# A change to a kernel

A Trainium2 kernel in raw Bass. Each change is traced through the code before it is run; then its result is given, and at the end why.

## The inputs

From the reference program:

~~~python
D_MODEL = 2048
BATCH = 1
SEQ = 512
DEPTH = 1
CHUNK = 64
MEM_LEN = 256
EPS = 1e-6
GDN_HEAD_DIM = 128
GDN_WIDTH = D_MODEL // 2
GDN_HEADS = GDN_WIDTH // GDN_HEAD_DIM
CONV_WIDTH = 4
S5_WIDTH = D_MODEL // 2
S5_GROUP = 16
S5_GROUPS = S5_WIDTH // S5_GROUP
S5_STATE = 64
XA_HEADS = 4
XA_WIDTH = D_MODEL // 2
XA_HEAD_DIM = XA_WIDTH // XA_HEADS
N_BRANCHES = 3
IN_SPLITS = (3 * GDN_WIDTH, GDN_WIDTH, GDN_HEADS, GDN_HEADS, S5_WIDTH, S5_WIDTH, XA_WIDTH, XA_WIDTH, N_BRANCHES * D_MODEL)
kernel_name = 'hybrid_gdn_s5_memxattn_block'
_drawn_inputs = setup_inputs
def setup_inputs(seed: int = 0) -> dict:
    key = jax.random.key(seed)
    ks = jax.random.split(key, 28)
    f32 = jnp.float32
    L, G, P = DEPTH, S5_GROUPS, S5_STATE
    def nrm(k, shape, scale):
        return jax.random.normal(k, shape, f32) * scale
    in_width = sum(IN_SPLITS)
    dt = jnp.exp(jax.random.uniform(ks[6], (L, GDN_HEADS), f32, math.log(1e-3), math.log(1e-1)))
    n_idx = jnp.arange(P, dtype=f32)
    return {
        'x': nrm(ks[0], (BATCH, SEQ, D_MODEL), 1.0),
        'mem': nrm(ks[1], (BATCH, MEM_LEN, D_MODEL), 1.0),
        'norm_g': 1.0 + nrm(ks[2], (L, D_MODEL), 0.02),
        'w_in': nrm(ks[3], (L, D_MODEL, in_width), D_MODEL ** -0.5),
        'conv_w': nrm(ks[4], (L, CONV_WIDTH, 3 * GDN_WIDTH), CONV_WIDTH ** -0.5),
        'gdn_a_log': jnp.log(jax.random.uniform(ks[5], (L, GDN_HEADS), f32, 1.0, 16.0)),
        'gdn_dt_bias': dt + jnp.log(-jnp.expm1(-dt)),
        'gdn_norm_g': 1.0 + nrm(ks[7], (L, GDN_HEAD_DIM), 0.02),
        's5_lambda_re': -0.5 + nrm(ks[8], (L, G, P), 0.01),
        's5_lambda_im': math.pi * n_idx + nrm(ks[9], (L, G, P), 0.01),
        's5_log_dt': jax.random.uniform(ks[10], (L, G), f32, math.log(1e-3), math.log(1e-1)),
        's5_b_re': nrm(ks[11], (L, G, P, S5_GROUP), (2 * S5_GROUP) ** -0.5),
        's5_b_im': nrm(ks[12], (L, G, P, S5_GROUP), (2 * S5_GROUP) ** -0.5),
        's5_c_re': nrm(ks[13], (L, G, S5_GROUP, P), (2 * P) ** -0.5),
        's5_c_im': nrm(ks[14], (L, G, S5_GROUP, P), (2 * P) ** -0.5),
        's5_d': nrm(ks[15], (L, S5_WIDTH), 1.0),
        's5_w_glu': nrm(ks[16], (L, S5_WIDTH, 2 * S5_WIDTH), S5_WIDTH ** -0.5),
        'mem_norm_g': 1.0 + nrm(ks[17], (L, D_MODEL), 0.02),
        'w_kv_mem': nrm(ks[18], (L, D_MODEL, 2 * XA_WIDTH), D_MODEL ** -0.5),
        'w_br_a': nrm(ks[19], (L, GDN_WIDTH, D_MODEL), GDN_WIDTH ** -0.5),
        'w_br_b': nrm(ks[20], (L, S5_WIDTH, D_MODEL), S5_WIDTH ** -0.5),
        'w_br_c': nrm(ks[21], (L, XA_WIDTH, D_MODEL), XA_WIDTH ** -0.5),
        'w_out': nrm(ks[22], (L, D_MODEL, D_MODEL), D_MODEL ** -0.5),
        'final_g': 1.0 + nrm(ks[23], (D_MODEL,), 0.02),
    }
def setup_inputs(seed=0):
    import zlib
    import numpy as np
    out = dict(_drawn_inputs(seed))
    spreads = {}
    factors = {'norm_g': 5.057,
     'gdn_norm_g': 31.615,
     's5_lambda_re': 64.0,
     's5_lambda_im': 64.0,
     's5_log_dt': 64.0,
     's5_b_re': 64.0,
     's5_b_im': 64.0,
     's5_c_re': 64.0,
     's5_c_im': 64.0,
     'mem_norm_g': 8.0,
     'final_g': 8.274}
    for name, (base, spread) in spreads.items():
        noise = np.random.default_rng([zlib.crc32(name.encode()), seed]).standard_normal(out[name].shape)
        drawn = base * np.exp(spread * noise) if base else spread * noise
        out[name] = __import__('jax').numpy.asarray(drawn.astype(out[name].dtype))
    for name, factor in factors.items():
        out[name] = (out[name] * factor).astype(out[name].dtype)
    return out
~~~

## The kernel

This version passes the check below. Parts that the changes do not touch are left out, as marked.

~~~python
from contextlib import ExitStack
import numpy as np
import concourse.bass as bass
from concourse import mybir
F32 = mybir.dt.float32
F32R = mybir.dt.float32r
ALU = mybir.AluOpType
ACT = mybir.ActivationFunctionType
AX_X = mybir.AxisListType.X
P = 128
S = 512
D = 2048
KD = D // P
NT = S // P
W = 1024
KW = W // P
MEM = 256
MT = MEM // P
HEADS = 8
# ... lines 20 to 57 left out
def count(j, first, per):
    return j[0] * per + (first + per * j[1])
def wait(e, s, value):
    if isinstance(value, int) and value <= 0:
        return
    e.wait_ge(s, value)
# ... lines 64 to 69 left out
def build(nc, x, mem, norm_g, w_in, conv_w, a_log, dt_bias, gdn_g, lam_re, lam_im, log_dt, b_re, b_im,
          c_re, c_im, s5_d, w_glu, mem_g, w_kv, w_a, w_b, w_c, w_out, final_g, consts, out):
    with ExitStack() as ctx:
# ... lines 73 to 75 left out
        k.norm_g, k.mem_g, k.gdn_g, k.s5_d, k.final_g = norm_g[0], mem_g[0], gdn_g[0], s5_d[0], final_g
# ... lines 77 to 81 left out
        k.gated_d = [nc.dram_tensor(f"gated_{n}", [W, S], F32, kind="Internal").ap() for n in "cba"]
        k.gates_d = nc.dram_tensor("gates", [3 * D, S], F32, kind="Internal").ap()
# ... lines 84 to 87 left out
        def sems(*names):
            return [ctx.enter_context(nc.semaphore(name)) for name in names]
        k.ps = [ctx.enter_context(nc.psum_tensor(f"bank{n}", [P, S], F32)) for n in range(8)]
        k.uh = sb(ctx, "uh", [KD, S], F32R)
        k.ul = sb(ctx, "ul", [KD, S], F32R)
# ... lines 93 to 106 left out
        k.stat = sb(ctx, "stat", [40])
        k.raw, k.wh, k.wl = [k.raw0, k.raw1], [k.wh0, k.wh1], [k.wl0, k.wl1]
        k.gk = [k.gk0, k.gk1]
        k.mat = {name: k.cst[:, n * P:(n + 1) * P] for n, name in enumerate(MATS)}
        k.col = {name: k.cst[:, C_COL + n:C_COL + n + 1] for n, name in enumerate(COLS)}
# ... lines 112 to 178 left out
            k.mb = sb(area, "mb", [S])
            k.gr = [sb(area, f"gr{q}", [S]) for q in range(4)]
            k.hr = [sb(area, f"hr{q}", [S]) for q in range(4)]
            k.gi0 = sb(area, "gi0", [S])
            k.gi1 = sb(area, "gi1", [S])
            k.pt = sb(area, "pt", [S])
            k.zbs = sb(area, "zbs", [S])
        with ExitStack() as area:
            k.zv0 = sb(area, "zv0", [S])
# ... lines 188 to 194 stand in the diff
                k.gl = sb(b, "gl", [KW, S], F32R)
                with ExitStack() as a:
                    k.gst = sb(a, "gst", [KW, S])
                    k.gates0 = sb(a, "gates0", [2, S])
                    k.gates1 = sb(a, "gates1", [2, S])
                with ExitStack() as a:
                    k.yst = sb(a, "yst", [KW, S])
            with ExitStack() as b:
                k.hrow = sb(b, "hrow", [NT, D])
                k.xr = sb(b, "xr", [NT, S])
                k.fg = sb(b, "fg", [D])
                k.xsq = sb(b, "xsq", [S])
                k.ssq = sb(b, "ssq", [NT, 4])
        k.sp_waits, k.pool_waits, k.w_hi, k.w_lo = \
            sems("sp_waits", "pool_waits", "w_hi", "w_lo")
        k.w_used, k.phase_end = \
            sems("w_used", "phase_end")
        k.w_in_half = sems("w_in0", "w_in1", "w_in2", "w_in3")
        k.cst_in, k.rows_in, k.rows_zero, k.mem_in, k.wba_in = \
            sems("cst_in", "rows_in", "rows_zero", "mem_in", "wba_in")
        k.prm_ps, k.prm, k.ldt_rows, k.x_sq, k.x_root, k.x_scale = \
            sems("prm_ps", "prm", "ldt_rows", "x_sq", "x_root", "x_scale")
        k.x_tr, k.u_hi, k.u_lo, k.link, k.alink = \
            sems("x_tr", "u_hi", "u_lo", "link", "alink")
        k.wba_hi, k.wba_lo, k.ba_ps, k.ba_s, k.ba_tr, k.g_done, k.gsum_ps, k.p_act = \
            sems("wba_hi", "wba_lo", "ba_ps", "ba_s", "ba_tr", "g_done", "gsum_ps", "p_act")
        k.p_dve, = \
            sems("p_dve")
        k.x_in = sems("x_in0", "x_in1", "x_in2", "x_in3")
        k.xa_out, k.xa_vtr, k.xa_v, k.xa_sc, k.xa_max, k.xa_exp = \
            sems("xa_out", "xa_vtr", "xa_v", "xa_sc", "xa_max", "xa_exp")
        k.xa_sum, k.xa_p, k.xa_ptr, k.xa_pt, k.xa_o, k.xa_og = \
            sems("xa_sum", "xa_p", "xa_ptr", "xa_pt", "xa_o", "xa_og")
        k.xa_st0, k.xa_st1 = \
            sems("xa_st0", "xa_st1")
        k.mx_out, k.zb_st, k.pad_zero, k.z_kept = \
            sems("mx_out", "zb_st", "pad_zero", "z_kept")
        k.sliced, k.conv, k.gu, k.silu, k.sq, k.ss = \
            sems("sliced", "conv", "gu", "silu", "sq", "ss")
        k.rsum, k.root, k.er_s, k.dd, k.dec, k.rn = \
            sems("rsum", "root", "er_s", "dd", "dec", "rn")
        k.qk, k.vtr, k.vb_s, k.ktr, k.kb, k.kk = \
            sems("qk", "vtr", "vb_s", "ktr", "kb", "kk")
        k.kq, k.pm, k.lm, k.qkt, k.ltr, k.lt_s = \
            sems("kq", "pm", "lm", "qkt", "ltr", "lt_s")
        k.tu_s, k.lx, k.xm, k.lp, k.tus, k.wt = \
            sems("tu_s", "lx", "xm", "lp", "tus", "wt")
        k.wtn, k.vp, k.vn_s, k.op, k.sp_s, k.st_s = \
            sems("wtn", "vp", "vn_s", "op", "sp_s", "st_s")
        k.osq, k.sso, k.oroot, k.orn, k.og, k.g_st = \
            sems("osq", "sso", "oroot", "orn", "og", "g_st")
        k.s5_in, k.s5_w, k.s5_tr, k.bc_s, k.args, k.tab = \
            sems("s5_in", "s5_w", "s5_tr", "bc_s", "args", "tab")
        k.bu, k.mod, k.dem, k.yp, k.ysum, k.y_st = \
            sems("bu", "mod", "dem", "yp", "ysum", "y_st")
        k.gt_st = sems("gt_st0", "gt_st1")
        k.gt_in = sems("gt_in0", "gt_in1")
        k.y_in, k.y_act, k.y_hi, k.y_lo, k.glu_ps, k.sig = \
            sems("y_in", "y_act", "y_hi", "y_lo", "glu_ps", "sig")
        k.zb_in0, k.zb_in1, k.gv0, k.gv1, k.gb_st0, k.gb_st1 = \
            sems("zb_in0", "zb_in1", "gv0", "gv1", "gb_st0", "gb_st1")
        k.ga_in, k.g_hi, k.g_lo = \
# ... lines 257 to 264 stand in the diff
            k.sp = sp
            sync_program(k, sp)
        @block.gpsimd
        def _(pool):
            pool_program(k, pool)
        @block.scalar
        def _(act):
            scalar_program(k, act)
        @block.vector
        def _(dve):
            vector_program(k, dve)
        @block.tensor
        def _(pe):
            tensor_program(k, pe)
B_XA = 0
B_MIX = B_XA + 8 * XH
PER = 10
B_GT = B_MIX + PER * HEADS
B_GLU = B_GT + KD
B_BR = B_GLU + KW
B_OUT = B_BR + 3 * KW
N_BLOCKS = B_OUT + 16
def end_phase(k, e, n):
    e.drain().then_inc(k.phase_end, 1)
    e.wait_ge(k.phase_end, 4 * n)
def load_halves(k, sp, w0, per, j, sources):
    slot = w0 % 2
    for half, src in enumerate(sources):
        n = src.shape[1]
        wait_apart(k, sp, k.w_used, count(j, 2 * w0 + half - 3, 2 * per))
        dst = k.raw[slot][:, half * 1024:(half + 1) * 1024].rearrange("p (k c) -> p k c", k=n)
        sp.dma_start(dst, src).then_inc(k.w_in_half[2 * slot + half], 16)
def columns(w, c, n=P):
    return w[:, bass.ds(c, n)].rearrange("(k p) c -> p k c", p=P)
def load_fm(k, sp, w0, per, j, w, c):
    v = columns(w, c)
    load_halves(k, sp, w0, per, j, [v[:, 0:8, :], v[:, 8:16, :]])
def load_fm8(k, sp, w0, per, j, w, c, c2):
    load_halves(k, sp, w0, per, j, [columns(w, c), columns(w, c2)])
def load_tm(k, sp, w0, per, j, w, rows, c):
    v = columns(w, c, S)
    load_halves(k, sp, w0, per, j, [v[:, rows:rows + 2, :], v[:, rows + 2:rows + 4, :]])
def split_hi(k, act, w0, per=0, j=(0, 0)):
    slot = w0 % 2
    for half in range(2):
        c = slice(half * 1024, (half + 1) * 1024)
        wait(act, k.w_in_half[2 * slot + half], count(j, 16 * (w0 // 2 + 1), 8 * per))
        wait(act, k.w_used, count(j, 2 * w0 + half - 3, 2 * per))
        act.activation(k.wh[slot][:, c], k.raw[slot][:, c], ACT.Copy).then_inc(k.w_hi, 1)
def split_lo(k, dve, w0, per=0, j=(0, 0)):
    slot = w0 % 2
    for half in range(2):
        c = slice(half * 1024, (half + 1) * 1024)
        wait(dve, k.w_hi, count(j, 2 * w0 + half + 1, 2 * per))
        dve.tensor_tensor(k.wl[slot][:, c], k.raw[slot][:, c], k.wh[slot][:, c].bitcast(F32),
                          ALU.subtract).then_inc(k.w_lo, 1)
def mm3(pe, o, ah, al, bh, bl, start, stop):
    pe.matmul(o, ah, bh, start=start, stop=False)
    pe.matmul(o, ah, bl, start=False, stop=False)
    return pe.matmul(o, al, bh, start=False, stop=stop)
def row_tiles(k, pe, slot, o, tiles, at_tile, acth, actl, n_tiles):
    for n, t in enumerate(tiles):
        a = bass.ts(at_tile + n, P)
        mm = mm3(pe, o, k.wh[slot][:, a], k.wl[slot][:, a], acth[:, t, :], actl[:, t, :],
                 t == 0, t == n_tiles - 1)
    return mm
def eighth(k, pe, w0, per, j, q, acth, actl, n, outs, before):
    slot = w0 % 2
    if q == 0:
        wait(pe, outs, count(j, w0 - before - 1, per))
    if q in (0, 4):
        wait(pe, k.w_lo, count(j, 2 * w0 + q // 4 + 1, 2 * per))
    mm = row_tiles(k, pe, slot, k.ps[slot][:, 0:n], range(2 * q, 2 * q + 2), 2 * q, acth, actl, KD)
    if q in (3, 7):
        mm.then_inc(k.w_used, 1)
def sync_program(k, sp):
# ... lines 341 to 350 left out
    sp.dma_start(k.alog_b[:, :], k.a_log.partition_broadcast(P)).then_inc(k.rows_in, 16)
    sp.dma_start(k.dtb_b[:, :], k.dt_bias.partition_broadcast(P)).then_inc(k.rows_in, 16)
# ... lines 353 to 357 left out
    def attention_loads(j):
        for b, (w, c0) in enumerate(((k.w_kv, 0), (k.w_kv, W), (k.w_in, QC0), (k.w_in, ZC0))):
# ... lines 360 to 364 left out
    with sp.Fori(1, XH) as i:
        attention_loads((i, 0))
    def mixer_loads(j):
        for b, c0 in enumerate(MIX_COLS):
            gate = b in MIX_GATES
            load_fm(k, sp, B_MIX + b, PER, j, k.w_in,
                    count(j, G0 + MIX_GATES.index(b) * P, 4 * P) if gate else count(j, c0, P))
    def s5_loads(j):
        wait_apart(k, sp, k.s5_w, count(j, 0, 13))
        for n, b in enumerate((k.b_re, k.b_im)):
            sp.dma_start(k.braw[:, n, :, :], b[bass.ds(count(j, 0, 8), 8)].rearrange("(q g) s i -> (g s) q i", g=2)).then_inc(k.s5_in, 16)
        for n, c in enumerate((k.c_re, k.c_im)):
            sp.dma_start(k.craw[:, n, :], c[bass.ds(count(j, 0, 8), 8)].rearrange("g i s -> (g i) s")).then_inc(k.s5_in, 16)
# ... lines 378 to 380 left out
    with sp.Fori(1, HEADS) as i:
        mixer_loads((i, 0))
        s5_loads((i, 0))
    with sp.Fori(0, KD // 2) as i:
        for t in range(2):
            load_fm(k, sp, B_GT + t, 2, (i, 0), k.w_in, count((i, 0), G0 + (4 * HEADS + t) * P, 2 * P))
    with sp.Fori(0, KW // 2) as i:
        for t in range(2):
            c = count((i, 0), t * P, 2 * P)
            load_fm8(k, sp, B_GLU + t, 2, (i, 0), k.w_glu, c, c + W)
    for n, br in enumerate(BRANCHES):
        with sp.Fori(0, KD // 4) as i:
            for pair in range(2):
                c = count((i, 0), 2 * pair * P, 4 * P)
                load_fm8(k, sp, B_BR + KW * n + pair, 2, (i, 0), k.branch_w[br], c, c + P)
# ... lines 396 to 401 stand in the diff
BRANCHES = (0, 2, 1)
def pool_program(k, pool):
    pool.memset(k.rows2[:, :], 0.0).then_inc(k.rows_zero, 1)
    end_phase(k, pool, 1)
    def attention_store(j):
        for t in range(2):
            wait_apart(k, pool, k.xa_og, count(j, t + 1, 2))
            pool.dma_start(k.gated_d[0][bass.ds(count(j, t * P, 2 * P), P), :], k.ox[:, t, :]).then_inc([k.xa_st0, k.xa_st1][t], 16)
    with pool.Fori(0, XH) as i:
# ... lines 411 to 413 left out
    end_phase(k, pool, 2)
# ... lines 415 to 417 left out
    def mixer(j, l):
        tcos, tsin, gi = [k.tcos0, k.tcos1], [k.tsin0, k.tsin1], [k.gi0, k.gi1]
        def arguments(q):
# ... lines 421 to 425 left out
            ts, tt = pool.tensor_scalar, pool.tensor_tensor
            ts(k.karg[:, :], k.tvec, hi_, ROUND, ALU.mult, ALU.add).then_inc(k.args, 1)
            ts(k.farg[:, :], k.tvec, hi_, None, ALU.mult).then_inc(k.args, 1)
            wait_apart(k, pool, k.args, n + 1)
            ts(k.karg[:, :], k.karg[:, :], -ROUND, None, ALU.add).then_inc(k.args, 1)
            wait_apart(k, pool, k.args, n + 3)
            tt(k.farg[:, :], k.farg[:, :], k.karg[:, :], ALU.subtract).then_inc(k.args, 1)
            wait_apart(k, pool, k.args, n + 4)
            ts(k.karg[:, :], k.tvec, lo_, None, ALU.mult).then_inc(k.args, 1)
            wait_apart(k, pool, k.args, n + 5)
            tt(k.farg[:, :], k.farg[:, :], k.karg[:, :], ALU.add).then_inc(k.args, 1)
            wait_apart(k, pool, k.args, n + 6)
            ts(k.farg[:, :], k.farg[:, :], 0.4999999, -0.4999999, ALU.min, ALU.max).then_inc(k.args, 1)
        def turn_back(q):
# ... lines 440 to 444 left out
            for o, (c1, c2, op) in ((h, (c, s, ALU.subtract)), (a, (s, c, ALU.add))):
# ... lines 446 to 451 left out
        def masks():
            wait_apart(k, pool, k.dec, count(j, 2, 2))
            pool.tensor_tensor(k.dl[:, :, :], k.dl[:, :, :],
                               k.mat["strict"].unsqueeze(1).to_broadcast([P, NT, P]), ALU.mult).then_inc(k.pm, 1)
            wait_apart(k, pool, k.pm, count(j, 1, 4))
            pool.tensor_tensor(k.dl[:, :, :], k.dl[:, :, :],
                               k.hph[:, 0, :].unsqueeze(2).to_broadcast([P, NT, P]), ALU.mult).then_inc(k.pm, 1)
            pool.tensor_tensor(k.du[:, :, :], k.du[:, :, :],
                               k.mat["upper"].unsqueeze(1).to_broadcast([P, NT, P]), ALU.mult).then_inc(k.pm, 1)
# ... lines 461 to 464 left out
        def store_s5():
            wait_apart(k, pool, k.ysum, count(l, 1, 1))
            pool.dma_start(k.y_d[bass.ds(at(l) * P, P), :], k.ma[:, :]).then_inc(k.y_st, 16)
        def store_head():
            wait_apart(k, pool, k.og, count(l, 2, 2))
            pool.dma_start(k.gated_d[2][bass.ds(at(l) * P, P), :],
# ... lines 471 to 476 left out
    def gate_store(j):
        wait_apart(k, pool, k.mx_out, count(j, M_ZB + 1, PER))
        pool.dma_start(k.zb_d[bass.ds(at(j) * P, P), :], k.zbs[:, :]).then_inc(k.zb_st, 16)
# ... lines 480 to 482 left out
    with pool.Fori(2, HEADS) as i:
# ... lines 484 to 489 left out
    pool.wait_ge(k.g_st, 16 * HEADS)
    end_phase(k, pool, 3)
    pool.dma_start(k.yst[:, :, :], k.y_d.rearrange("(t p) s -> p t s", p=P)).then_inc(k.y_in, 16)
    def glu(j):
        for t in range(2):
            zv, gg = [k.zv0, k.zv1][t], [k.gg0, k.gg1][t]
            row = count(j, t * P, 2 * P)
            wait_apart(k, pool, [k.gv0, k.gv1][t], count(j, 0, 2))
# ... lines 498 to 535 stand in the diff
    pe.wait_ge(k.cst_in, 16)
    pe.wait_ge(k.rows_in, 160)
    pe.wait_ge(k.ldt_rows, 1)
    pe.transpose(ps[4][:, 0:P], k.rows1[:, :], ident).then_inc(k.prm_ps, 1)
    pe.transpose(ps[5][:, 0:P], k.rows2[:, :], ident).then_inc(k.prm_ps, 1)
    for t in range(KD):
        pe.wait_ge(k.x_scale, NT)
        wait(pe, k.u_lo, t - 3)
        for m in range(NT):
# ... lines 545 to 547 left out
    for t in range(KD):
        pe.wait_ge(k.x_scale, NT + MT)
        pe.wait_ge(k.u_lo, KD + t - 3)
# ... lines 551 to 554 left out
        mm = mm3(pe, ps[6][0:16, :], k.wbah[:, t * 16:(t + 1) * 16], k.wbal[:, t * 16:(t + 1) * 16],
                 k.uh[:, t, :], k.ul[:, t, :], t == 0, t == KD - 1)
# ... lines 557 to 559 left out
        mm = pe.transpose(ps[5][:, m * 16:(m + 1) * 16], k.ba_rows[:, m * P:(m + 1) * P], ident[0:16, 0:16])
    mm.then_inc(k.ba_tr, 1)
    end_phase(k, pe, 1)
    def at_big(j, b):
        hl, n = ((k.uh, k.ul), S) if b >= 4 else ((k.mh, k.ml), MEM)
# ... lines 565 to 693 left out
        mm = pe.matmul(ps[6][:, c], k.tu[:, n, :], k.vb[:, n, :], start=True, stop=n == 0)
# ... lines 695 to 705 left out
        mm = pe.matmul(ps[2][:, c], k.vn[:, n, :], k.du[:, n, :], start=True, stop=n == 0)
# ... lines 707 to 803 left out
    with pe.Fori(2, HEADS) as i:
# ... lines 805 to 811 left out
    def glu(j):
        for t in range(2):
            w0 = B_GLU + t
            if isinstance(j[0], int):
                pe.wait_ge(k.mx_out, B_GLU - B_MIX - 1 + t)
            wait(pe, [k.gv0, k.gv1][t], count(j, 0, 2))
            if t == 0:
                pe.wait_ge(k.y_lo, KW)
            wait(pe, k.w_lo, count(j, 2 * w0 + 1, 4))
            row_tiles(k, pe, t, ps[t][:, :], range(KW), 0, k.gh, k.gl, KW).then_inc(k.w_used, 1)
            wait(pe, k.w_lo, count(j, 2 * w0 + 2, 4))
            row_tiles(k, pe, t, ps[2 + t][:, :], range(KW), KW, k.gh, k.gl, KW).then_inc(k.w_used, 1)
# ... lines 824 to 831 stand in the diff
                d = 2 * pair + half
                wait(pe, k.prod, count(j, 16 * n + d - 3, 4))
                wait(pe, k.w_lo, count(j, 2 * w0 + half + 1, 4))
# ... lines 835 to 866 stand in the diff
def scalar_program(k, act):
    ps, col = k.ps, k.col
    done = [0]
    def step(instruction):
        instruction.then_inc(k.alink, 1)
        done[0] += 1
        act.wait_ge(k.alink, done[0])
    act.wait_ge(k.cst_in, 16)
    for m in range(NT):
        act.wait_ge(k.x_in[m], 16)
        step(act.activation(k.junk[:, :], k.xs[:, m, :], ACT.Square, accum_out=k.stat[:, m:m + 1]))
    act.activation(k.stat[:, 8:12], k.stat[:, 0:4], ACT.Sqrt, bias=col["eps"], scale=1 / D).then_inc(k.x_root, 1)
    act.wait_ge(k.mem_in, 16 * MT)
    for m in range(MT):
        step(act.activation(k.junk[:, :], k.xs[:, NT + m, :], ACT.Square, accum_out=k.stat[:, 4 + m:5 + m]))
    act.activation(k.stat[:, 12:14], k.stat[:, 4:6], ACT.Sqrt, bias=col["eps"], scale=1 / D).then_inc(k.x_root, 1)
    act.wait_ge(k.wba_in, 16)
    act.activation(k.wbah[:, :], k.wba[:, :], ACT.Copy).then_inc(k.wba_hi, 1)
    act.wait_ge(k.prm, 2)
    for t, (gain, hi, _, n) in enumerate(normed_tiles(k)):
        act.wait_ge(k.x_tr, t + 1)
        act.activation(hi, ps[t % 4][:, 0:n], ACT.Copy, scale=gain).then_inc(k.u_hi, 1)
    split_hi(k, act, B_XA)
    end_phase(k, act, 1)
    def at_exp(j, m):
        act.wait_ge(k.xa_max, count(j, 2 * m + 2, 8))
        wait(act, k.xa_ptr, count(j, 0, 2))
        act.activation(k.px[:, m, :], ps[4 + m % 2][:, 0:MEM], ACT.Exp, bias=k.stat[:, 24 + m:25 + m],
                       scale=1 / 16, accum_out=k.stat[:, 28 + m:29 + m]).then_inc(k.xa_exp, 1)
    def at_out(j, b):
        act.wait_ge(k.w_used, count(j, 2 * (B_XA + b + 1), 16))
# ... lines 898 to 900 left out
        elif b < 4:
# ... lines 902 to 905 left out
        if b < 4:
            act.activation([k.kt, k.vt][b // 2][:, t, :], o[:, 0:MEM], ACT.Copy).then_inc(k.xa_out, 1)
        else:
            act.activation([k.qx, k.zx][b // 2 - 2][:, t, :], o[:, :], ACT.Copy if b < 6 else ACT.Silu).then_inc(k.xa_out, 1)
    def s5_parameters():
        tp = k.tp
        act.wait_ge(k.prm, 2)
        act.activation(tp[:, 0, :], k.prm2[:, 64:96], ACT.Exp).then_inc(k.p_act, 1)
        act.wait_ge(k.p_dve, 1)
        act.activation(tp[:, 2, :], tp[:, 1, :], ACT.Exp).then_inc(k.p_act, 1)
        act.wait_ge(k.p_dve, 2)
        step(act.activation(tp[:, 4, :], tp[:, 3, :], ACT.Sin, scale=TWO_PI))
        step(act.activation(tp[:, 5, :], tp[:, 3, :], ACT.Abs))
        act.activation(tp[:, 5, :], tp[:, 5, :], ACT.Sin, scale=-TWO_PI, bias=col["quarter"]).then_inc(k.p_act, 1)
    def delta_parameters():
        act.wait_ge(k.ba_tr, 1)
        ba = ps[5][:, 0:NT * 16].rearrange("p (m c) -> p m c", m=NT)
        act.activation(k.hp[:, 0, :, :], ba[:, :, 0:HEADS], ACT.Exp, scale=-1.0).then_inc(k.p_act, 1)
        act.wait_ge(k.p_dve, 3)
        step(act.activation(k.hp[:, 2, :, :], k.hp[:, 1, :, :], ACT.Abs))
        step(act.activation(k.hp[:, 2, :, :], k.hp[:, 2, :, :], ACT.Exp, scale=-1.0))
        act.activation(k.alog_b[:, :], k.alog_b[:, :], ACT.Exp).then_inc(k.p_act, 1)
        act.wait_ge(k.p_dve, 4)
        act.activation(k.hp[:, 2, :, :], k.hp[:, 2, :, :], ACT.Ln).then_inc(k.p_act, 1)
    def summed_decays():
        act.wait_ge(k.gsum_ps, 1)
        act.activation(k.hp[:, 2, :, :], ps[7][:, 0:NT * HEADS].rearrange("p (m h) -> p m h", m=NT), ACT.Exp).then_inc(k.p_act, 1)
# ... lines 933 to 945 left out
    def tile_out(a, b):
        act.wait_ge(k.w_used, count(a, 2 * (B_MIX + b + 1), 2 * PER))
        o = ps[b % 2]
        if b in (M_Q, M_K, M_V):
            n = (M_Q, M_K, M_V).index(b)
            wait(act, k.conv, count(a, 4 * n + 4 - 12, 12))
            act.activation([k.qraw, k.kraw, k.vraw][n][:, 3:3 + S], o[:, :], ACT.Copy).then_inc(k.mx_out, 1)
# ... lines 953 to 958 left out
        elif b == M_XB:
            wait(act, k.ysum, count(a, 0, 1))
            wait(act, k.bu, count(a, 0, 4))
            act.activation(k.xb[:, :], o[:, :], ACT.Copy).then_inc(k.mx_out, 1)
# ... lines 963 to 965 left out
    def gate_store(row, n, o, stored, out):
        wait(act, k.gt_st[n], stored)
# ... lines 968 to 974 left out
    def s5_tables(j, q):
# ... lines 976 to 983 left out
        act.activation(c[:, :], c[:, :], ACT.Sin, scale=-TWO_PI, bias=col["quarter"]).then_inc(k.tab, 1)
    def s5_matrices(j):
        act.wait_ge(k.s5_tr, count(j, 1, 1))
        wait(act, k.yp, count(j, 0, 1))
        act.activation(k.bc[:, :, :], ps[5][:, :].rearrange("p (n c) -> p n c", n=4), ACT.Copy).then_inc(k.bc_s, 1)
# ... lines 989 to 995 left out
    def key_root(j):
        act.wait_ge(k.ss, count(j, 1, 2))
        act.activation(k.rk[:, :], ps[6][:, :], ACT.Sqrt, bias=col["eps"]).then_inc(k.root, 1)
        act.wait_ge(k.rsum, count(j, 1, 1))
        act.activation(k.er[:, :, :], ps[7][:, :].rearrange("p (n c) -> p n c", n=NT), ACT.Exp).then_inc(k.er_s, 1)
    def query_root(j):
        act.wait_ge(k.ss, count(j, 2, 2))
        act.activation(k.rq[:, :], ps[2][:, :], ACT.Sqrt, bias=col["eps128"], scale=float(P)).then_inc(k.root, 1)
    def decays(j):
# ... lines 1005 to 1007 left out
        act.activation(k.dl[:, :, :], k.dl[:, :, :], ACT.Exp, scale=-1.0).then_inc(k.dec, 1)
    def keep_z(j):
        wait(act, k.og, count(j, 0, 2))
        act.activation(k.zk[:, :], k.zs[:, :], ACT.Copy).then_inc(k.z_kept, 1)
    def lower_turned(j):
# ... lines 1013 to 1015 left out
        act.activation(k.lt[:, :, :], ps[6][:, :].rearrange("p (n c) -> p n c", n=NT), ACT.Copy).then_inc(k.lt_s, 1)
    def weights_out(l):
        act.wait_ge(k.wt, count(l, 1, 1))
        act.activation(k.dl[:, :, :], ps[2][:, :].rearrange("p (n c) -> p n c", n=NT), ACT.Copy, scale=-1.0).then_inc(k.wtn, 1)
    def new_values(l, n):
        act.wait_ge(k.vp, count(l, n + 1, 4))
        act.activation(k.vn[:, n, :], ps[6][:, n * P:(n + 1) * P], ACT.Copy).then_inc(k.vn_s, 1)
# ... lines 1023 to 1025 left out
    def output_root(l):
        act.wait_ge(k.sso, count(l, 1, 1))
        act.activation(k.lt[:, :, :], ps[6][:, :].rearrange("p (n c) -> p n c", n=NT), ACT.Sqrt, bias=col["eps"],
                       scale=1 / P).then_inc(k.oroot, 1)
    def mixer(a, j, l, gate=None, blocks=PER):
# ... lines 1031 to 1061 left out
    with act.Fori(2, HEADS) as i:
        mixer((i, 0), (i, -1), (i, -2))
    mixer((HEADS, 0), (HEADS, -1), (HEADS, -2), gate=0)
    mixer((HEADS + 1, 0), None, (HEADS, -1), gate=PER, blocks=2)
    end_phase(k, act, 3)
    split_hi(k, act, B_GT + 13)
    gate_out(12)
    split_hi(k, act, B_GT + 14)
    act.wait_ge(k.y_in, 16)
    for t in range(KW):
        act.activation(k.yst[:, t, :], k.yst[:, t, :], ACT.Gelu_apprx_tanh).then_inc(k.y_act, 1)
    for t in range(KW):
        act.wait_ge(k.y_act, t + 1)
        act.activation(k.gh[:, t, :], k.yst[:, t, :], ACT.Copy).then_inc(k.y_hi, 1)
    gate_out(13)
    split_hi(k, act, B_GT + 15)
    gate_out(14)
    split_hi(k, act, B_GLU)
    gate_out(15)
    def glu(j):
        for t in range(2):
            split_hi(k, act, B_GLU + t + 1, 2, j)
# ... lines 1084 to 1115 stand in the diff
            act.wait_ge(k.h_s, n + 1)
# ... lines 1117 to 1124 stand in the diff
    def step(instruction):
        instruction.then_inc(k.link, 1)
        done[0] += 1
        dve.wait_ge(k.link, done[0])
    tt, ts, stt = dve.tensor_tensor, dve.tensor_scalar, dve.scalar_tensor_tensor
    dve.wait_ge(k.rows_in, 160)
    dve.tensor_copy(k.rows2[64:96, :].rearrange("q (g s) -> q g s", g=2),
                    k.ldt2[64:96, :].unsqueeze(2).to_broadcast([32, 2, NS])).then_inc(k.ldt_rows, 1)
    dve.wait_ge(k.prm_ps, 2)
# ... lines 1134 to 1136 left out
    def scale_rows(first, n, at_root):
        dve.wait_ge(k.x_root, at_root)
        step(dve.reciprocal(stat[:, 16 + first:16 + first + n], stat[:, 8 + first:8 + first + n]))
        for m in range(n):
            ts(k.xs[:, first + m, :], k.xs[:, first + m, :], stat[:, 16 + first + m:17 + first + m], None, ALU.mult).then_inc(k.x_scale, 1)
# ... lines 1142 to 1144 left out
    tt(k.wbal[:, :], k.wba[:, :], k.wbah[:, :].bitcast(F32), ALU.subtract).then_inc(k.wba_lo, 1)
    for t, (gain, hi, lo, n) in enumerate(normed_tiles(k)):
        dve.wait_ge(k.u_hi, t + 1)
        stt(lo, ps[t % 4][:, 0:n], gain, hi.bitcast(F32), ALU.mult, ALU.subtract).then_inc(k.u_lo, 1)
    dve.wait_ge(k.ba_ps, 1)
    dve.tensor_copy(k.ba_rows, ps[6][0:16, :]).then_inc(k.ba_s, 1)
    split_lo(k, dve, B_XA)
    end_phase(k, dve, 1)
    def at_max(j, m):
        dve.wait_ge(k.xa_sc, count(j, m + 1, 4))
        wait(dve, k.xa_exp, count(j, m - 3, 4))
        dve.reduce_max(stat[:, 20 + m:21 + m], ps[4 + m % 2][:, 0:MEM], AX_X).then_inc(k.xa_max, 1)
        dve.wait_ge(k.xa_max, count(j, 2 * m + 1, 8))
        ts(stat[:, 24 + m:25 + m], stat[:, 20 + m:21 + m], -1 / 16, None, ALU.mult).then_inc(k.xa_max, 1)
    def at_norm(j, m):
        dve.wait_ge(k.xa_exp, count(j, m + 1, 4))
        dve.reciprocal(stat[:, 32 + m:33 + m], stat[:, 28 + m:29 + m]).then_inc(k.xa_sum, 1)
        dve.wait_ge(k.xa_sum, count(j, m + 1, 4))
        ts(k.px[:, m, :], k.px[:, m, :], stat[:, 32 + m:33 + m], None, ALU.mult).then_inc(k.xa_p, 1)
# ... lines 1164 to 1173 left out
        elif n in (3, 4):
# ... lines 1175 to 1184 left out
    def s5_angles():
        dve.wait_ge(k.p_act, 1)
        tt(T(1), lr, T(0), ALU.mult).then_inc(k.p_dve, 1)
# ... lines 1188 to 1198 left out
        ts(T(3), T(3), 0.4999999, -0.4999999, ALU.min, ALU.max).then_inc(k.p_dve, 1)
    def s5_factors():
        dve.wait_ge(k.p_act, 3)
# ... lines 1202 to 1214 left out
    def delta_parameters():
        ba = ps[5][:, 0:NT * 16].rearrange("p (m c) -> p m c", m=NT)
        rep = lambda v: v.unsqueeze(1).to_broadcast([P, NT, HEADS])
        dve.wait_ge(k.p_act, 4)
        step(ts(hp[:, 0, :, :], hp[:, 0, :, :], 1.0, None, ALU.add))
        step(dve.reciprocal(hp[:, 0, :, :], hp[:, 0, :, :]))
        tt(hp[:, 1, :, :], ba[:, :, HEADS:16], rep(k.dtb_b[:, :]), ALU.add).then_inc(k.p_dve, 1)
        dve.wait_ge(k.p_act, 5)
        ts(hp[:, 2, :, :], hp[:, 2, :, :], 1.0, None, ALU.add).then_inc(k.p_dve, 1)
        dve.wait_ge(k.p_act, 6)
# ... lines 1225 to 1257 left out
    def s5_matrices(j):
# ... lines 1259 to 1262 left out
        br, bi = k.braw[:, 0, :, :], k.braw[:, 1, :, :]
# ... lines 1264 to 1339 left out
    def level_p(j, l):
        dve.wait_ge(k.lp, count(j, l, 6))
        if l < 6:
            tt(k.tl[:, :, :], k.tl[:, :, :], chunked(ps[6][:, :]), ALU.subtract).then_inc(k.tus, 1)
        tt(k.tu[:, :, :], k.tu[:, :, :], chunked(ps[7][:, :]), ALU.subtract).then_inc(k.tus, 1)
    def state(j, n):
# ... lines 1346 to 1349 left out
        else:
            stt(k.st[:, :], k.st[:, :], k.er[:, n, P - 1:P], ps[7][:, 0:P], ALU.mult, ALU.add).then_inc(k.st_s, 1)
    def gated(j):
        dve.wait_ge(k.oroot, count(j, 1, 1))
        dve.reciprocal(k.tl[:, :, :], k.lt[:, :, :]).then_inc(k.orn, 1)
        dve.wait_ge(k.orn, count(j, 1, 1))
        stt(k.kbg[:, :, :], chunked(ps[2][:, :]), k.prm2[:, 104:105], k.tl[:, :, :], ALU.mult, ALU.mult).then_inc(k.og, 1)
# ... lines 1357 to 1359 left out
    def s5_states(j, q, part):
# ... lines 1361 to 1377 left out
        if part:
            for g in (gr, gi):
                dve.tensor_tensor_scan(g[:, :], k.s5h[:, 0, q:q + 1].to_broadcast([P, S]), g[:, :], 0.0,
                                       ALU.mult, ALU.add).then_inc(k.mod, 1)
    def s5_sum(j):
        dve.wait_ge(k.yp, count(j, 1, 1))
        stt(k.ma[:, :], k.xb[:, :], k.dh[:, 0:1], ps[5][:, :], ALU.mult, ALU.add).then_inc(k.ysum, 1)
# ... lines 1385 to 1418 left out
    with dve.Fori(2, HEADS) as i:
# ... lines 1420 to 1422 left out
    end_phase(k, dve, 3)
    split_lo(k, dve, B_GT + 13)
    split_lo(k, dve, B_GT + 14)
    for t in range(KW):
        dve.wait_ge(k.y_hi, t + 1)
        tt(k.gl[:, t, :], k.yst[:, t, :], k.gh[:, t, :].bitcast(F32), ALU.subtract).then_inc(k.y_lo, 1)
    split_lo(k, dve, B_GT + 15)
    split_lo(k, dve, B_GLU)
    def glu(j):
        for t in range(2):
            gg, zv, gv = [k.gg0, k.gg1][t], [k.zv0, k.zv1][t], [k.gv0, k.gv1][t]
            split_lo(k, dve, B_GLU + t + 1, 2, j)
            dve.wait_ge(k.sig, count(j, t + 1, 2))
            tt(gg[:, :], ps[t][:, :], gg[:, :], ALU.mult).then_inc(gv, 1)
# ... lines 1437 to 1479 stand in the diff
            if m < 3:
                dve.wait_ge(k.o_ps, 3 * c + m + 1)
            else:
# ... lines 1483 to 1495 stand in the diff
def kernel(**inputs):
    import concourse.bacc as _bacc
    from concourse.bass_utils import run_bass_kernel_spmd as _run
    nc = _bacc.Bacc("TRN2", target_bir_lowering=False, num_devices=1)
    arrays, args = {}, []
    for name in _INS + ["consts"]:
        a = constants() if name == "consts" else np.ascontiguousarray(inputs[name])
        arrays[f"in_{name}_dram"] = a
        args.append(nc.dram_tensor(f"in_{name}_dram", a.shape, mybir.dt.from_np(a.dtype), kind="ExternalInput").ap())
    args.append(nc.dram_tensor("out_0_dram", (1, S, D), F32, kind="ExternalOutput").ap())
# ... lines 1506 to 1508 left out
~~~

## The check

Each version is built for the chip and then run in the instruction-level simulator with its race detector on. The run must end, and the outputs must be finite and agree with the reference within bounds. A version can fail by a data race, a semaphore race, a deadlock, NaN or inf, wrong values, a read of memory that it has not written, or a refusal by the build. The simulator fills memory that was never written with NaN and refuses most reads of bytes that still belong to an earlier tile.

## Change 1, to the kernel above

~~~diff
--- before.py
+++ after.py
@@ -188,7 +188,6 @@
             k.zv1 = sb(area, "zv1", [S])
             k.gg0 = sb(area, "gg0", [S])
             k.gg1 = sb(area, "gg1", [S])
-        with ExitStack() as area:
             k.merged = sb(area, "merged", [KD, S])
             with ExitStack() as b:
                 k.gh = sb(b, "gh", [KW, S], F32R)
@@ -257,8 +256,10 @@
             sems("ga_in", "g_hi", "g_lo")
         k.prod, k.mrg, k.m_hi, k.m_lo, k.o_ps, k.xr_in = \
             sems("prod", "mrg", "m_hi", "m_lo", "o_ps", "xr_in")
-        k.fg_in, k.h_s, k.h_sq, k.fin, k.o_st = \
-            sems("fg_in", "h_s", "h_sq", "fin", "o_st")
+        k.fg_in, k.h_s, k.h_sq, k.h_fg, k.o_st = \
+            sems("fg_in", "h_s", "h_sq", "h_fg", "o_st")
+        k.r_sum, k.r_root, k.r_rec, k.fin_a = \
+            sems("r_sum", "r_root", "r_rec", "fin_a")
         block = ctx.enter_context(nc.Block())
         @block.sync
         def _(sp):
@@ -396,6 +397,12 @@
     with sp.Fori(0, 4) as i:
         for kb in range(4):
             load_tm(k, sp, B_OUT + kb, 4, (i, 0), k.w_out, 4 * kb, i * S)
+    for m in range(NT):
+        sp.wait_ge(k.fin_a, m + 1)
+        sp.dma_start(k.out[m * P:(m + 1) * P, 0:W], k.hrow[:, m, 0:W]).then_inc(k.o_st, 16)
+        sp.wait_ge(k.h_fg, 3 * NT + 2 * m + 2)
+        sp.dma_start(k.out[m * P:(m + 1) * P, W:D], k.hrow[:, m, W:D]).then_inc(k.o_st, 16)
+    sp.wait_ge(k.o_st, 16 * 2 * NT)
 MIX_COLS = (Q0, K0, V0, None, ZB0, None, ZA0, None, None, XB0)
 MIX_GATES = (3, 5, 7, 8)
 M_Q, M_K, M_V, M_ZB, M_ZA, M_XB = 0, 1, 2, 4, 6, 9
@@ -498,38 +505,46 @@
             pool.dma_start(zv[:, :], k.zb_d[bass.ds(row, P), :]).then_inc([k.zb_in0, k.zb_in1][t], 16)
             wait_apart(k, pool, [k.gv0, k.gv1][t], count(j, 2, 2))
             pool.dma_start(k.gated_d[1][bass.ds(row, P), :], gg[:, :]).then_inc([k.gb_st0, k.gb_st1][t], 16)
+    def branch_load(n):
+        pool.dma_start(k.gst[:, :, :], k.gated_d[BRANCHES[n]].rearrange("(t p) s -> p t s", p=P)).then_inc(k.ga_in, 16)
+    def gate_load(m):
+        n, pair = m // KW, m % KW
+        row = (2 - BRANCHES[n]) * D + 2 * pair * P
+        pool.dma_start([k.gates0, k.gates1][m % 2][:, :, :], k.gates_d[row:row + 2 * P, :]
+                       .rearrange("(t p) s -> p t s", p=P)).then_inc(k.gt_in[m % 2], 16)
     glu((0, 0))
     pool.wait_ge(k.y_lo, KW)
-    pool.dma_start(k.gst[:, :, :], k.gated_d[0].rearrange("(t p) s -> p t s", p=P)).then_inc(k.ga_in, 16)
-    with pool.Fori(1, KW // 2) as i:
-        glu((i, 0))
-    pool.wait_ge(k.gb_st0, 8 * KW)
-    pool.wait_ge(k.gb_st1, 8 * KW)
-    end_phase(k, pool, 4)
-    for n, br in enumerate(BRANCHES):
-        if n:
-            pool.wait_ge(k.g_lo, KW * n)
-            pool.dma_start(k.gst[:, :, :], k.gated_d[br].rearrange("(t p) s -> p t s", p=P)).then_inc(k.ga_in, 16)
-        for pair in range(KW):
-            m = KW * n + pair
-            if m > 1 and m - 2 < KW:
-                pool.wait_ge(k.prod, 2 * (m - 1))
-            elif m > 1:
-                pool.wait_ge(k.mrg, 2 * (m - 1) - KD)
-            row = (2 - br) * D + 2 * pair * P
-            pool.dma_start([k.gates0, k.gates1][m % 2][:, :, :], k.gates_d[row:row + 2 * P, :]
-                           .rearrange("(t p) s -> p t s", p=P)).then_inc(k.gt_in[m % 2], 16)
-    end_phase(k, pool, 5)
-    pool.dma_start(k.fg[:, :], k.final_g.partition_broadcast(P)).then_inc(k.fg_in, 16)
+    branch_load(0)
+    pool.wait_ge(k.gt_st[0], 16 * 24)
+    pool.wait_ge(k.gt_st[1], 16 * 24)
+    gate_load(0)
+    gate_load(1)
+    glu((1, 0))
+    glu((2, 0))
+    pool.wait_ge(k.g_lo, KW)
+    branch_load(1)
+    glu((3, 0))
     x_v = k.x.rearrange("(m p) c -> p m c", p=P)
-    for c in range(4):
+    for m in range(2, 3 * KW):
+        if m - 2 < KW:
+            pool.wait_ge(k.prod, 2 * (m - 1))
+        else:
+            pool.wait_ge(k.mrg, 2 * (m - 1) - KD)
+        gate_load(m)
+        if m == 6:
+            pool.wait_ge(k.gb_st0, 8 * KW)
+            pool.wait_ge(k.gb_st1, 8 * KW)
+            pool.wait_ge(k.g_lo, 2 * KW)
+            branch_load(2)
+        if m == 2 * KW:
+            pool.wait_ge(k.g_lo, 3 * KW)
+            pool.dma_start(k.fg[:, :], k.final_g.partition_broadcast(P)).then_inc(k.fg_in, 16)
+            for n in range(NT):
+                pool.dma_start(k.xr[:, n, :], x_v[:, n, 0:S]).then_inc(k.xr_in, 16)
+    for c in range(1, 4):
         for m in range(NT):
-            wait(pool, k.h_s, 4 * (c - 1) + m + 1)
+            pool.wait_ge(k.h_s, 4 * (c - 1) + m + 1)
             pool.dma_start(k.xr[:, m, :], x_v[:, m, c * S:(c + 1) * S]).then_inc(k.xr_in, 16)
-    for m in range(NT):
-        pool.wait_ge(k.fin, m + 1)
-        pool.dma_start(k.out[m * P:(m + 1) * P, :], k.hrow[:, m, :]).then_inc(k.o_st, 16)
-    pool.wait_ge(k.o_st, 16 * NT)
 def tensor_program(k, pe):
     ps, mat = k.ps, k.mat
     ident, ones = mat["ident"], mat["ones"]
@@ -824,8 +839,8 @@
     glu((0, 0))
     with pe.Fori(1, KW // 2) as i:
         glu((i, 0))
-    end_phase(k, pe, 4)
     def products(n, j):
+        hi, lo = branch_halves(k, n)
         for pair in range(2):
             w0 = B_BR + KW * n + pair
             for half in range(2):
@@ -835,32 +850,47 @@
                 for t in range(KW):
                     if isinstance(j[0], int) and d == 0:
                         pe.wait_ge(k.g_lo, KW * n + t + 1)
-                    mm = row_tiles(k, pe, w0 % 2, ps[4 + d][:, :], [t], half * KW + t, k.gh, k.gl, KW)
+                    mm = row_tiles(k, pe, w0 % 2, ps[4 + d][:, :], [t], half * KW + t, hi, lo, KW)
                 mm.then_inc(k.w_used, 1)
     for n in range(3):
         products(n, (0, 0))
         with pe.Fori(1, KD // 4) as i:
             products(n, (i, 0))
-    end_phase(k, pe, 5)
+    def output(c, kb, half, m):
+        b = B_OUT + 4 * c + kb
+        slot = b % 2
+        pe.wait_ge(k.w_lo, 2 * b + half + 1)
+        for n in (2 * half, 2 * half + 1):
+            t = 4 * kb + n
+            if m == 0 and c == 0:
+                pe.wait_ge(k.m_lo, t + 1)
+            a, w = bass.ts(m, P), bass.ts(n, S)
+            mm = mm3(pe, ps[4 * (c % 2) + m][:, :], k.uh[:, t, a], k.ul[:, t, a],
+                     k.wh[slot][:, w], k.wl[slot][:, w], t == 0, t == KD - 1)
+        return mm
     for c in range(4):
-        for kb in range(4):
-            b = B_OUT + 4 * c + kb
-            slot = b % 2
-            if kb == 0:
-                wait(pe, k.h_s, 4 * (c - 1))
+        if c == 1:
+            pe.wait_ge(k.mrg, 2 * KD)
+        wait(pe, k.h_s, 4 * (c - 1))
+        for kb in range(4 if c < 3 else 2):
             for half in range(2):
-                pe.wait_ge(k.w_lo, 2 * b + half + 1)
                 for m in range(NT):
-                    for n in (2 * half, 2 * half + 1):
-                        t = 4 * kb + n
-                        if m == 0 and c == 0:
-                            pe.wait_ge(k.m_lo, t + 1)
-                        a, w = bass.ts(m, P), bass.ts(n, S)
-                        mm = mm3(pe, ps[4 * (c % 2) + m][:, :], k.uh[:, t, a], k.ul[:, t, a],
-                                 k.wh[slot][:, w], k.wl[slot][:, w], t == 0, t == KD - 1)
+                    mm = output(c, kb, half, m)
                     if kb == 3 and half and m < 3:
                         mm.then_inc(k.o_ps, 1)
                 mm.then_inc(k.w_used, 1)
+    for m in range(3):
+        for half in range(2):
+            output(3, 2, half, m)
+    for m in range(3):
+        for half in range(2):
+            mm = output(3, 3, half, m)
+        mm.then_inc(k.o_ps, 1)
+    for kb in (2, 3):
+        for half in range(2):
+            output(3, kb, half, 3).then_inc(k.w_used, 1)
+def branch_halves(k, n):
+    return [(k.uh[:, 0:KW, :], k.ul[:, 0:KW, :]), (k.uh[:, KW:KD, :], k.ul[:, KW:KD, :]), (k.gh, k.gl)][n]
 def normed_tiles(k):
     return [(k.prm1[:, 96 + t:97 + t], k.uh[:, t, :], k.ul[:, t, :], S) for t in range(KD)] + \
         [(k.prm1[:, 112 + t:113 + t], k.mh[:, t, :], k.ml[:, t, :], MEM) for t in range(KD)]
@@ -1084,32 +1114,40 @@
             act.wait_ge(k.w_used, count(j, 2 * (B_GLU + t + 1), 4))
             wait(act, [k.gb_st0, k.gb_st1][t], count(j, 0, 16))
             act.activation([k.gg0, k.gg1][t][:, :], ps[2 + t][:, :], ACT.Sigmoid).then_inc(k.sig, 1)
+    def branch_hi(n, tiles=range(KW)):
+        hi, _ = branch_halves(k, n)
+        if tiles[0] == 0:
+            act.wait_ge(k.ga_in, 16 * (n + 1))
+            if n == 2:
+                act.wait_ge(k.w_used, 2 * B_BR)
+        for t in tiles:
+            act.activation(hi[:, t, :], k.gst[:, t, :], ACT.Copy).then_inc(k.g_hi, 1)
+    def merged_hi(t):
+        act.wait_ge(k.mrg, KD + t + 1)
+        act.activation(k.uh[:, t, :], k.merged[:, t, :], ACT.Copy).then_inc(k.m_hi, 1)
     glu((0, 0))
-    with act.Fori(1, KW // 2) as i:
-        glu((i, 0))
-    act.wait_ge(k.gt_st[0], 16 * 24)
-    act.wait_ge(k.gt_st[1], 16 * 24)
-    end_phase(k, act, 4)
-    def branch_hi(n):
-        act.wait_ge(k.ga_in, 16 * (n + 1))
-        for t in range(KW):
-            act.activation(k.gh[:, t, :], k.gst[:, t, :], ACT.Copy).then_inc(k.g_hi, 1)
-    def merge_weights(n, j):
-        for pair in range(2):
-            split_hi(k, act, B_BR + KW * n + pair + 1, 2, j)
+    glu((1, 0))
+    act.wait_ge(k.w_used, 2 * (B_GT + 16))
+    branch_hi(0)
+    glu((2, 0))
+    glu((3, 0))
     for n in range(3):
-        act.wait_ge(k.w_used, 2 * (B_BR + KW * n))
-        branch_hi(n)
-        merge_weights(n, (0, 0))
-        with act.Fori(1, KD // 4) as i:
-            merge_weights(n, (i, 0))
-    end_phase(k, act, 5)
-    for t in range(KD):
-        act.activation(k.uh[:, t, :], k.merged[:, t, :], ACT.Copy).then_inc(k.m_hi, 1)
+        for b in range(KW):
+            split_hi(k, act, B_BR + KW * n + b + 1)
+            if n == 0 and b < 4:
+                branch_hi(1, (2 * b, 2 * b + 1))
+            if n == 1:
+                branch_hi(2, (b,))
+            if n == 2 and b:
+                merged_hi(2 * b - 2)
+                merged_hi(2 * b - 1)
+    split_hi(k, act, B_OUT + 1)
+    merged_hi(KD - 2)
+    merged_hi(KD - 1)
     for c in range(4):
         for kb in range(4):
             w = B_OUT + 4 * c + kb + 1
-            if w < N_BLOCKS:
+            if B_OUT + 1 < w < N_BLOCKS:
                 split_hi(k, act, w)
         for m in range(NT):
             n = 4 * c + m
@@ -1117,8 +1155,11 @@
             wait(act, k.h_sq, n)
             act.activation(k.xsq[:, :], k.hrow[:, m, c * S:(c + 1) * S], ACT.Square,
                            accum_out=k.ssq[:, m, c:c + 1]).then_inc(k.h_sq, 1)
-    act.wait_ge(k.p_dve, 6)
-    act.activation(k.stat[:, 8:12], k.stat[:, 0:4], ACT.Sqrt, bias=col["eps"], scale=1 / D).then_inc(k.p_act, 1)
+            if c == 3:
+                act.wait_ge(k.r_sum, m + 1)
+                act.activation(k.stat[:, 8 + m:9 + m], k.stat[:, m:m + 1], ACT.Sqrt, bias=col["eps"], scale=1 / D).then_inc(k.r_root, 1)
+                act.wait_ge(k.r_rec, m + 1)
+                act.activation(k.hrow[:, m, 0:W], k.hrow[:, m, 0:W], ACT.Copy, scale=k.stat[:, 16 + m:17 + m]).then_inc(k.fin_a, 1)
 def vector_program(k, dve):
     ps, mat, col, stat, tp, hp = k.ps, k.mat, k.col, k.stat, k.tp, k.hp
     done = [0]
@@ -1437,43 +1478,52 @@
             dve.wait_ge(gv, count(j, 1, 2))
             dve.wait_ge([k.zb_in0, k.zb_in1][t], count(j, 16, 16))
             tt(gg[:, :], gg[:, :], zv[:, :], ALU.mult).then_inc(gv, 1)
-    glu((0, 0))
-    with dve.Fori(1, KW // 2) as i:
-        glu((i, 0))
-    end_phase(k, dve, 4)
-    def branch_lo(n):
-        for t in range(KW):
+    def branch_lo(n, tiles=range(KW)):
+        hi, lo = branch_halves(k, n)
+        for t in tiles:
             dve.wait_ge(k.g_hi, KW * n + t + 1)
-            tt(k.gl[:, t, :], k.gst[:, t, :], k.gh[:, t, :].bitcast(F32), ALU.subtract).then_inc(k.g_lo, 1)
-    def merge(n, j):
-        for pair in range(2):
-            w0 = B_BR + KW * n + pair
-            split_lo(k, dve, w0 + 1, 2, j)
-            dve.wait_ge(k.gt_in[pair], count(j, 16 * (4 * n + 1), 16))
-            for half in range(2):
-                d = 2 * pair + half
-                gate = [k.gates0, k.gates1][pair][:, half:half + 1, :]
-                m = k.merged[:, bass.ds(count(j, d, 4), 1), :]
-                dve.wait_ge(k.w_used, count(j, 2 * w0 + half + 1, 4))
-                if n == 0:
-                    tt(m, ps[4 + d][:, :].unsqueeze(1), gate, ALU.mult).then_inc(k.prod, 1)
-                else:
-                    tt(gate, ps[4 + d][:, :].unsqueeze(1), gate, ALU.mult).then_inc(k.prod, 1)
-                    dve.wait_ge(k.prod, count(j, 16 * n + d + 1, 4))
-                    tt(m, m, gate, ALU.add).then_inc(k.mrg, 1)
-    for n in range(3):
-        branch_lo(n)
-        merge(n, (0, 0))
-        with dve.Fori(1, KD // 4) as i:
-            merge(n, (i, 0))
-    end_phase(k, dve, 5)
-    for t in range(KD):
+            tt(lo[:, t, :], k.gst[:, t, :], hi[:, t, :].bitcast(F32), ALU.subtract).then_inc(k.g_lo, 1)
+    def merged_lo(t):
         dve.wait_ge(k.m_hi, t + 1)
         tt(k.ul[:, t, :], k.merged[:, t, :], k.uh[:, t, :].bitcast(F32), ALU.subtract).then_inc(k.m_lo, 1)
+    def merge(n, b):
+        dve.wait_ge(k.gt_in[b % 2], 16 * (4 * n + b // 2 + 1))
+        for half in range(2):
+            t = 2 * b + half
+            bank = ps[4 + t % 4][:, :].unsqueeze(1)
+            gate = [k.gates0, k.gates1][b % 2][:, half:half + 1, :]
+            m = k.merged[:, t:t + 1, :]
+            dve.wait_ge(k.w_used, 2 * (B_BR + KW * n + b) + half + 1)
+            if n == 0:
+                tt(m, bank, gate, ALU.mult).then_inc(k.prod, 1)
+            else:
+                tt(gate, bank, gate, ALU.mult).then_inc(k.prod, 1)
+                dve.wait_ge(k.prod, KD * n + t + 1)
+                tt(m, m, gate, ALU.add).then_inc(k.mrg, 1)
+    glu((0, 0))
+    glu((1, 0))
+    branch_lo(0)
+    glu((2, 0))
+    glu((3, 0))
+    for n in range(3):
+        for b in range(KW):
+            split_lo(k, dve, B_BR + KW * n + b + 1)
+            if n == 0 and b < 4:
+                branch_lo(1, (2 * b, 2 * b + 1))
+            if n == 1:
+                branch_lo(2, (b,))
+            merge(n, b)
+            if n == 2 and b:
+                merged_lo(2 * b - 2)
+                merged_lo(2 * b - 1)
+    split_lo(k, dve, B_OUT + 1)
+    merged_lo(KD - 2)
+    merged_lo(KD - 1)
+    dve.wait_ge(k.fg_in, 16)
     for c in range(4):
         for kb in range(4):
             w = B_OUT + 4 * c + kb + 1
-            if w < N_BLOCKS:
+            if B_OUT + 1 < w < N_BLOCKS:
                 split_lo(k, dve, w)
         dve.wait_ge(k.xr_in, 64 * (c + 1))
         for m in range(NT):
@@ -1483,13 +1533,21 @@
                 dve.wait_ge(k.w_used, 2 * (B_OUT + 4 * c + 4))
             tt(k.hrow[:, m, c * S:(c + 1) * S], ps[4 * (c % 2) + m][:, :], k.xr[:, m, :],
                ALU.add).then_inc(k.h_s, 1)
-    dve.wait_ge(k.h_sq, 16)
-    dve.reduce_sum(stat[:, 0:4], k.ssq[:, :, :], AX_X).then_inc(k.p_dve, 2)
-    dve.wait_ge(k.p_act, 8)
-    step(dve.reciprocal(stat[:, 16:20], stat[:, 8:12]))
-    dve.wait_ge(k.fg_in, 16)
-    for m in range(NT):
-        stt(k.hrow[:, m, :], k.hrow[:, m, :], stat[:, 16 + m:17 + m], k.fg[:, :], ALU.mult, ALU.mult).then_inc(k.fin, 1)
+            if c == 3:
+                scalar = k.stat[:, 16 + m:17 + m]
+                dve.wait_ge(k.h_sq, 13 + m)
+                dve.reduce_sum(stat[:, m:m + 1], k.ssq[:, m, :], AX_X).then_inc(k.r_sum, 1)
+                dve.wait_ge(k.r_root, m + 1)
+                dve.reciprocal(scalar, stat[:, 8 + m:9 + m]).then_inc(k.r_rec, 1)
+                dve.wait_ge(k.r_rec, m + 1)
+                dve.wait_ge(k.h_fg, 3 * NT)
+                ts(k.hrow[:, m, W:3 * S], k.hrow[:, m, W:3 * S], scalar, None, ALU.mult).then_inc(k.h_fg, 1)
+                stt(k.hrow[:, m, 3 * S:D], k.hrow[:, m, 3 * S:D], scalar, k.fg[:, 3 * S:D], ALU.mult, ALU.mult).then_inc(k.h_fg, 1)
+        if c < 3:
+            for m in range(NT):
+                a = slice(c * S, (c + 1) * S)
+                dve.wait_ge(k.h_sq, 4 * c + m + 1)
+                tt(k.hrow[:, m, a], k.hrow[:, m, a], k.fg[:, a], ALU.mult).then_inc(k.h_fg, 1)
 _INS = ["x", "mem", "norm_g", "w_in", "conv_w", "gdn_a_log", "gdn_dt_bias", "gdn_norm_g", "s5_lambda_re",
         "s5_lambda_im", "s5_log_dt", "s5_b_re", "s5_b_im", "s5_c_re", "s5_c_im", "s5_d", "s5_w_glu",
         "mem_norm_g", "w_kv_mem", "w_br_a", "w_br_b", "w_br_c", "w_out", "final_g"]
~~~

### Trace

1. Hunks in order.
   - The `with ExitStack() as area:` before `merged` goes. `zv0, zv1, gg0, gg1` now stay allocated beside `merged`, `gh`, `gl`, `gst`, `gates0/1`.
   - Semaphore `fin` goes; `h_fg`, `r_sum`, `r_root`, `r_rec`, `fin_a` come.
   - SP: eight output stores in halves of `hrow`.
   - Pool: loads interleaved with glu, phase ends 4 and 5 dropped.
   - PE: `branch_halves`, `output`, a new c=3 order, phase ends dropped.
   - ACT and DVE: branch splits placed inside the weight splits, merged splits inside n=2, and per-tile finish through `stat` and `hrow`.

2. Space, from printed shapes, bytes per partition. Persistent in `ctx`: `uh` and `ul` are `[KD, S]` at 4 bytes, 16·512·4 = 32768 each, so 65536. `raw0/1`, `wh0/1`, `wl0/1` are sliced to `half * 1024:(half + 1) * 1024` for half 0 and 1, so 2048 columns, 8192 bytes each. Six make 49152, if none of them share bytes. They serve every phase. Sum, if so: 114688.

3. The merged area: `zv0, zv1, gg0, gg1` 4·2048 = 8192. `merged` 32768. `gh`, `gl` 2·16384 = 32768. `gst` 16384. `gates0/1` 2·4096 = 8192. Peak 98304. The former peak was 90112, because `zv0`…`gg1` had been released before `merged`.

4. Total, if so: 114688 + 98304 = 212992, before `cst`, `stat` and the parameter tiles. `cst` holds at least `ident`, `ones`, `strict` and `upper`, 512 bytes each, 2048. `stat` adds 160. The sum, if so, is 215200. `prm1`, `prm2`, `gk0`, `gk1` come on top.

5. The limit: the Trainium skill's SBUF page gives 224 KiB active on trn2 less 16 KiB of DMA-descriptor scratch, about 208 KiB = 212992. That sum exceeds it by over 2,000 bytes. Without the change the same count is 207008, which leaves nearly 6,000 bytes, consistent with the passing version. Could `raw`, `wh`, `wl` be released earlier? Not for the merged area: `load_halves`, `split_hi` and `split_lo` write them for `B_OUT` blocks, and `k.raw` is bound beside `k.stat` before the areas. Their declaration lines (93 to 106) are left out; their extents follow from use, but not whether two of them share bytes. Could the scratch be smaller? `Bacc("TRN2", target_bir_lowering=False, num_devices=1)` asks for nothing different, and the pool issues DMAs. The likely finding is an allocation without room.

6. Aliasing among phase buffers. `yst` shares bytes with `gst`; `branch_load(0)` follows `pool.wait_ge(k.y_lo, KW)`. `hrow` covers `gh` and `gl`; the first `h_s` write follows `merge(2, 7)`, which waited for `w_used` 2·B_OUT, so the last `gh` matmul is over. `xr` and `fg` cover `gst`; the loads follow `g_lo` 24. `xsq` and `ssq` cover `gates0`; ACT has waited for `mrg` 32. These are closed.

7. `uh[:, 0:8]` for branch 0: ACT waits `w_used` ≥ 2·(B_GT+16), so gate matmuls are over. `gh` for branch 2 waits `w_used` ≥ 2·B_BR. `merged_hi(0)` waits `mrg` 17, given by `merge(2, 0)`, after all branch 1 matmuls; branch 2 reads `gh`. No live operand is overwritten.

8. Does the pool stall against DVE? `glu((1, 0))` comes after `gt_st` 384 each; ACT issued `gate_out(15)` before its glu. `branch_load(1)` waits `g_lo` 8, from `branch_lo(0)` after DVE's glu 1. `m = 6` waits `prod` 10 from `merge(0, 4)` and `g_lo` 16 from b=3, then loads branch 2, which ACT wants only at n=1. `m = 9` waits `prod` 16; `m = 10` waits `mrg` 2; `m = 23` waits `mrg` 28, from `merge(2, 5)`. The gate counts for two buffers agree, and no cycle appears.

9. Weight splits: `B_BR+KW*n+b+1` covers `B_BR+1` to `B_OUT`, then `B_OUT+1` is explicit, and `B_OUT + 1 < w` skips its repeat. Block w needs w−2 used. At n=1, b=3, PE block 3 waits `prod` for tiles of block 1, already merged. At c=3, blocks 14 and 15 occupy both slots; 15 needs only 13 used. The four last `w_used` increments come from m=3, and DVE's m=3 waits for all of them.

10. Banks: c=0 uses 0 to 3; glu reads reached PE through `gb_st`, `ga_in`, `g_hi`, `g_lo`. c=1 waits `mrg` 32 before 4 to 7. c=2 and c=3 wait `h_s` 4 and 8. DVE reading bank 4 while PE writes bank 5 is a different bank.

11. Finish: ACT scales `hrow[:, m, 0:W]` after `r_rec`, while DVE's own wait for `h_fg` 12 stands after the reciprocal. Is ACT ordered behind the c=0 and c=1 gain products? Through later DVE instructions whose increments it waits for, `h_s` 9 and the reciprocal among them, in a strict FIFO queue. The Trainium skill warns about a directly following dependent read, and does not state outright that one later increment covers every earlier write. A residual, smaller doubt. Right half: `h_fg` 12+2m+2 covers both writes. `o_st` reaches 128. `ssq[:, m, :]` is complete at `h_sq` 13+m.

12. Weighing: synchronisation traces through, with the doubt of step 11 only. A space overrun would be met first and on every schedule, since it precedes any run. The forecast is a build refusal for lack of SBUF; what remains uncertain is the exact budget the allocator enforces and whether two of the weight buffers share bytes.

Verdict before the run: the build refuses it (chance of passing: 30 in 100).

### Result

The version passed the check.

## Why change 1 passed

A near version deadlocked:

~~~text
DeadlockException: Deadlock detected!
simulate(): machine quiescent with 5 timeline(s) still parked — deadlock:
  Core 0: DVE waits for PL, PL waits for DVE.
  The program has branches, so an instruction said to be still to come may never run.
  Core 0: DVE is stuck at I-4834 (EventSemaphore, just before kernel.py:1497): gt_in0 (Sem213) is 16 and must be >= 32. PL I-1431 (DMACopy, kernel.py:513) would add 16, but comes 1 instruction after I-1429, where PL is stuck; 10 more instructions would add to it.
[cut]
~~~

From that version to this one:

~~~diff
--- before.py
+++ after.py
@@ -259,6 +259,6 @@
         k.fg_in, k.h_s, k.h_sq, k.h_fg, k.o_st = \
             sems("fg_in", "h_s", "h_sq", "h_fg", "o_st")
-        k.r_sum, k.r_root, k.r_rec, k.fin_a, k.fin_d = \
-            sems("r_sum", "r_root", "r_rec", "fin_a", "fin_d")
+        k.r_sum, k.r_root, k.r_rec, k.fin_a = \
+            sems("r_sum", "r_root", "r_rec", "fin_a")
         block = ctx.enter_context(nc.Block())
         @block.sync
@@ -401,5 +401,5 @@
         sp.wait_ge(k.fin_a, m + 1)
         sp.dma_start(k.out[m * P:(m + 1) * P, 0:W], k.hrow[:, m, 0:W]).then_inc(k.o_st, 16)
-        sp.wait_ge(k.fin_d, m + 1)
+        sp.wait_ge(k.h_fg, 3 * NT + 2 * m + 2)
         sp.dma_start(k.out[m * P:(m + 1) * P, W:D], k.hrow[:, m, W:D]).then_inc(k.o_st, 16)
     sp.wait_ge(k.o_st, 16 * 2 * NT)
@@ -525,8 +525,4 @@
     branch_load(1)
     glu((3, 0))
-    pool.wait_ge(k.gb_st0, 8 * KW)
-    pool.wait_ge(k.gb_st1, 8 * KW)
-    pool.wait_ge(k.g_lo, 2 * KW)
-    branch_load(2)
     x_v = k.x.rearrange("(m p) c -> p m c", p=P)
     for m in range(2, 3 * KW):
@@ -536,4 +532,9 @@
             pool.wait_ge(k.mrg, 2 * (m - 1) - KD)
         gate_load(m)
+        if m == 6:
+            pool.wait_ge(k.gb_st0, 8 * KW)
+            pool.wait_ge(k.gb_st1, 8 * KW)
+            pool.wait_ge(k.g_lo, 2 * KW)
+            branch_load(2)
         if m == 2 * KW:
             pool.wait_ge(k.g_lo, 3 * KW)
@@ -1543,6 +1544,4 @@
                 ts(k.hrow[:, m, W:3 * S], k.hrow[:, m, W:3 * S], scalar, None, ALU.mult).then_inc(k.h_fg, 1)
                 stt(k.hrow[:, m, 3 * S:D], k.hrow[:, m, 3 * S:D], scalar, k.fg[:, 3 * S:D], ALU.mult, ALU.mult).then_inc(k.h_fg, 1)
-                dve.wait_ge(k.h_fg, 3 * NT + 2 * m + 2)
-                dve.sem_inc(k.fin_d, 1)
         if c < 3:
             for m in range(NT):
~~~

The easiest place to break is the pool's order of gate loads against `branch_load(2)`. DVE gives `g_lo` 8 in `branch_lo(0)`, then two per block from `branch_lo(1, (2 * b, 2 * b + 1))`. So `g_lo` is 14 at b=2 and reaches 16 only at b=3. Before b=3, `merge(0, 2)` needs `gt_in[0]` at 16·2 = 32, which `gate_load(2)` supplies.

The near version placed `pool.wait_ge(k.g_lo, 2 * KW)` ahead of the loop that issues `gate_load(2)`. Its message fits: `gt_in0` is 16 and must be >= 32, while the gate DMA I-1431 lies behind I-1429. The message does not name I-1429's semaphore; it is likely `g_lo`.

In this version `if m == 6:` puts that wait after `gate_load(6)`. By then `prod` 10 shows that `merge(0, 4)` is done, so `branch_lo` at b=3 has already given 16. The later `g_lo` 24 at m=16 comes from n=1, b=7, before `merge(1, 7)`, and that merge's `gate_load(15)` is already issued. The deciding rule comes from the code: on an in-order queue, a wait must not stand before an instruction on which its own increments depend.

The pass also shows that the enlarged area fits the builder.

The trace in hindsight. Step 2 went wrong, and steps 4 and 5 built on its sum. It counted `raw0/1` beside `wl0/1`, but the left-out lines 93 to 97 allocate `raw0` and `raw1` in an `ExitStack` that closes before `wl0` and `wl1` take the same bytes. With those bytes counted once the sum is 98304 + 98304 = 196608, with 2208 more for four matrices and `stat`. With all of `cst`, `gk0/1`, `prm1/2`, `s5p` and `hp` it is about 211,300, below the budget assumed, and the build accepted it. The active size of 224 KiB is 229376 bytes, 14176 above the 215200 that step 4 counted. The Trainium skill's SBUF page gives the usable figure only approximately, and no printed line shows the builder enforcing it. Its exact budget is not shown by the run.

That the old count left nearly 6,000 bytes was called consistent, but it tested nothing. Step 8 had the decisive reason, `g_lo` 16 from b=3 against `prod` 10, and steps 6, 9 and 10 recount correctly. Step 11's doubt about the gain products did not appear as a race in the passing run.

To carry over. When a bulk load with its wait is moved into a stream of per-block loads, count how far the consumer gets on the loads already issued, and check that this reaches the awaited value. A space sum is weak ground for forecasting a refusal while the declaration lines are left out, since buffers may share bytes.
